# A change to a kernel

A Trainium2 kernel in Tile for eight cores. Each change is traced through the code before it is run; then its result is given, and at the end why.

## The inputs

From the reference program:

~~~python
D_MODEL = 2048
BATCH = 1
SEQ = 512
DEPTH = 1
GLA_HEADS = 4
GLA_DK = D_MODEL // 16
GLA_DV = D_MODEL // 8
GLA_KEY_WIDTH = GLA_HEADS * GLA_DK
GLA_VAL_WIDTH = GLA_HEADS * GLA_DV
GLA_GATE_RANK = 16
GLA_TAU = 16.0
GLA_CHUNK = 64
CONV_WIDTH = D_MODEL // 2
CONV_KERNEL = 31
MIX_WIDTH = GLA_VAL_WIDTH + CONV_WIDTH
IN_WIDTH = 2 * GLA_KEY_WIDTH + 2 * GLA_VAL_WIDTH + GLA_GATE_RANK + 2 * CONV_WIDTH
SPLIT_Q = GLA_KEY_WIDTH
SPLIT_K = 2 * GLA_KEY_WIDTH
SPLIT_V = 2 * GLA_KEY_WIDTH + GLA_VAL_WIDTH
SPLIT_R = 2 * GLA_KEY_WIDTH + 2 * GLA_VAL_WIDTH
SPLIT_A = 2 * GLA_KEY_WIDTH + 2 * GLA_VAL_WIDTH + GLA_GATE_RANK
PEER_HEADS = 8
PEER_NKEYS = 128
PEER_EXPERTS = PEER_NKEYS * PEER_NKEYS
PEER_QDIM = 256
PEER_TOPK = 16
PEER_BLOCK = 128
LN_EPS = 1e-5
DEEPNORM_ALPHA = (2.0 * DEPTH) ** 0.25
DEEPNORM_BETA = (8.0 * DEPTH) ** -0.25
kernel_name = "hymba_gla_conformer_peer_deepnorm"
_drawn_inputs = setup_float32
def setup_float32(seed: int = 0) -> dict:
    key = jax.random.key(0)
    ks = jax.random.split(key, 20)
    def nrm(k, shape, scale):
        return jax.random.normal(k, shape, jnp.float32) * scale
    return {
        "x": nrm(ks[0], (BATCH, SEQ, D_MODEL), 1.0),
        "w_in": nrm(ks[1], (DEPTH, D_MODEL, IN_WIDTH), D_MODEL ** -0.5),
        "w_a2": nrm(ks[2], (DEPTH, GLA_GATE_RANK, GLA_KEY_WIDTH), GLA_GATE_RANK ** -0.5),
        "b_a": nrm(ks[3], (DEPTH, GLA_KEY_WIDTH), 0.1),
        "gla_norm_g": 1.0 + nrm(ks[4], (DEPTH, GLA_VAL_WIDTH), 0.02),
        "conv_w": nrm(ks[5], (DEPTH, CONV_KERNEL, CONV_WIDTH), CONV_KERNEL ** -0.5),
        "conv_b": nrm(ks[6], (DEPTH, CONV_WIDTH), 0.02),
        "conv_ln_g": 1.0 + nrm(ks[7], (DEPTH, CONV_WIDTH), 0.02),
        "conv_ln_b": nrm(ks[8], (DEPTH, CONV_WIDTH), 0.02),
        "w_out": nrm(ks[9], (DEPTH, MIX_WIDTH, D_MODEL), DEEPNORM_BETA * MIX_WIDTH ** -0.5),
        "ln1_g": 1.0 + nrm(ks[10], (DEPTH, D_MODEL), 0.02),
        "ln1_b": nrm(ks[11], (DEPTH, D_MODEL), 0.02),
        "w_q": nrm(ks[12], (DEPTH, D_MODEL, PEER_HEADS * PEER_QDIM), D_MODEL ** -0.5),
        "sub_k1": nrm(ks[13], (DEPTH, PEER_HEADS, PEER_NKEYS, PEER_QDIM // 2), (PEER_QDIM // 2) ** -0.5),
        "sub_k2": nrm(ks[14], (DEPTH, PEER_HEADS, PEER_NKEYS, PEER_QDIM // 2), (PEER_QDIM // 2) ** -0.5),
        "u_tab": nrm(ks[15], (DEPTH, PEER_EXPERTS, D_MODEL), D_MODEL ** -0.5),
        "v_tab": nrm(ks[16], (DEPTH, PEER_EXPERTS, D_MODEL), DEEPNORM_BETA),
        "ln2_g": 1.0 + nrm(ks[17], (DEPTH, D_MODEL), 0.02),
        "ln2_b": nrm(ks[18], (DEPTH, D_MODEL), 0.02),
    }
def setup_float32(seed=0):
    import zlib
    import numpy as np
    out = dict(_drawn_inputs(seed))
    spreads = {}
    factors = {'gla_norm_g': 3.402,
     'conv_ln_g': 2.992,
     'conv_ln_b': 3.311,
     'ln2_g': 2.824,
     'ln2_b': 2.842}
    for name, (base, spread) in spreads.items():
        noise = np.random.default_rng([zlib.crc32(name.encode()), seed]).standard_normal(out[name].shape)
        drawn = base * np.exp(spread * noise) if base else spread * noise
        out[name] = __import__('jax').numpy.asarray(drawn.astype(out[name].dtype))
    for name, factor in factors.items():
        out[name] = (out[name] * factor).astype(out[name].dtype)
    return out
def setup_inputs():
    return {k: jnp.asarray(v).astype(jnp.bfloat16) for k, v in setup_float32(0).items()}
~~~

## The kernel

This version passes the check below.

~~~python
from contextlib import ExitStack
import ml_dtypes
import numpy as np
import concourse.bass as bass
from concourse import mybir
BF = mybir.dt.bfloat16
F32 = mybir.dt.float32
U32 = mybir.dt.uint32
U16 = mybir.dt.uint16
ALU = mybir.AluOpType
ACT = mybir.ActivationFunctionType
GRP = [list(range(8))]
ALPHA = 2.0 ** 0.25
EPS = 1e-5
T = 512
NB = 2
TB = T // NB
NT = TB // 128
NCH = TB // 64
TC = TB // 8
ALLC = ("core_a", "core_b", "hbm")
HEAD = ("core_a", "core_b")
def input_shard_spec():
    return {
        "w_a2": (None, None, HEAD),
        "b_a": (None, HEAD),
        "gla_norm_g": (None, ALLC),
        "conv_w": (None, None, ALLC),
        "conv_b": (None, ALLC),
        "conv_ln_g": (None, ALLC),
        "conv_ln_b": (None, ALLC),
        "w_q": (None, None, ALLC),
        "sub_k1": (None, ALLC, None, None),
        "sub_k2": (None, ALLC, None, None),
        "u_tab": (None, ALLC, None),
        "v_tab": (None, ALLC, None),
    }
def bf_table():
    p = np.arange(128)
    t = np.zeros((128, 528), np.float32)
    t[:, 0:128] = np.eye(128)
    t[:, 128:256] = p[None, :]
    t[:, 256:384] = (p[:, None] <= p[None, :]) & (p[:, None] // 64 == p[None, :] // 64)
    t[:8, 384:512] = np.arange(8)[:, None] == (p[None, :] % 8)
    t[:, 512:528] = np.arange(16)[None, :]
    return t.astype(ml_dtypes.bfloat16)
def f32_table():
    p = np.arange(128)
    t = np.zeros((128, 384), np.float32)
    t[:, 0:128] = (p[:, None] // 8 == p[None, :] // 8) / 8.0
    t[:, 128:384] = (np.arange(256) % 64 != 0)[None, :]
    return t
def pair_table():
    t = np.zeros((8, 8, 128), np.float32)
    for c in range(8):
        for r in range(8):
            if r // 2 == c // 2:
                t[c, r, :] = 1.0 / 256.0
    return t.astype(ml_dtypes.bfloat16)
def kernel(tc, ins, outs):
    nc = tc.nc
    V, S, P, TE = nc.vector, nc.scalar, nc.gpsimd, nc.tensor
    SP = nc.sync
    out = outs[0]
    es = ExitStack()
    with es:
        es.enter_context(nc.allow_non_contiguous_dma(reason="strided loads"))
        es.enter_context(nc.allow_low_precision(reason="bf16 operands"))
        ET = mybir.EngineType
        es.enter_context(tc.manual_schedule(engines={ET.PE, ET.Activation, ET.DVE, ET.Pool, ET.SP}))
        ps = es.enter_context(tc.psum_pool(name="ps", bufs=8))
        P0 = es.enter_context(tc.sbuf_pool(name="p0", bufs=1))
        pu_cm = tc.sbuf_pool(name="pu", bufs=1, side="right")
        PU = pu_cm.__enter__()
        pm_cm = tc.sbuf_pool(name="pm", bufs=1)
        PM = pm_cm.__enter__()
        def bank(dt=F32, shape=(128, 512), name="mm"):
            return ps.tile(list(shape), dt, name=name, tag="mm")
        S.preload_act_table_set("natural_log_exp_and_others")
        psp = nc.sync.partition_id()
        pac = nc.scalar.partition_id()
        pvv = nc.vector.partition_id()
        engs = [nc.sync, nc.sync, nc.scalar, nc.scalar]
        pids = [psp, psp, pac, pac]
        table = {"cur": "exp"}
        def use(name):
            if table["cur"] != name:
                table["cur"] = name
                S.preload_act_table_set("natural_log_exp_and_others" if name == "exp" else "gelu_and_others")
        x = ins["x"][0]
        w_in = ins["w_in"][0]
        w_inv = w_in.rearrange("(q j r) c -> q r j c", q=4, j=16, r=32)
        xT = PM.tile([128, 16, T], BF, name="xT")
        w_cc = P0.tile([128, 16, 2, 128], BF, name="w_cc", tag="wa")
        w_qk = P0.tile([128, 16, 2, 128], BF, name="w_qk", tag="wb")
        w_vr = PM.tile([128, 16, 2, 128], BF, name="w_vr")
        w_a = P0.tile([128, 2, 16], BF, name="w_a")
        diag = PM.tile([128, 31, 128], BF, name="diag")
        c2 = PM.tile([128, 32 + T], BF, name="c2")
        w_o = P0.tile([128, 2, 16, 4, 32], BF, name="w_o")
        cb = P0.tile([128, 528], BF, name="cb")
        cf = P0.tile([128, 384], F32, name="cf")
        cw = PM.tile([31, 128], BF, name="cw")
        cwt = PM.tile([128, 32], BF, name="cwt")
        w_a2 = P0.tile([128, 128], BF, name="w_a2")
        small = P0.tile([128, 8], BF, name="small")
        smf = P0.tile([128, 8], F32, name="smf")
        ln1 = P0.tile([128, 2, 2], BF, name="ln1")
        ln1f = P0.tile([128, 2, 2], F32, name="ln1f")
        pairw = P0.tile([8, 128], BF, name="pairw")
        subk = PM.tile([128, 2, 128], BF, name="subk")
        subT = P0.tile([128, 2, 128], BF, name="subT")
        cmask = P0.tile([128, 128], U16, name="cmask")
        onec = P0.tile([128, 1], BF, name="onec")
        o1024 = P0.tile([8, 128], BF, name="o1024")
        o2048 = P0.tile([8, 128], BF, name="o2048")
        scm = P0.tile([128, NT, 128], BF, name="scm")
        xmy = P0.tile([128, 2, T], BF, name="xmy")
        hn = P0.tile([128, 4, 2, 128], BF, name="hn")
        HT0 = P0.tile([128, 8, 2, TB], BF, name="HT0")
        HT = [HT0, None]
        idb = cb[:, 0:128]
        iob = cb[:, 128:256]
        selb = cb[0:8, 384:512]
        ba, glag, convb, clg, clb = (smf[:, i:i + 1] for i in range(5))
        xst = [[PU.tile([128, 4, 512], BF, name="xs", tag="stage", bufs=4) for _ in range(2)] for _ in range(NB)]
        def load_x(b):
            for h in range(2):
                for q in range(4):
                    engs[q].dma_start(
                        out=xst[b][h][32 * q:32 * q + 32, :, :],
                        in_=x[b * TB + 128 * h:b * TB + 128 * h + 128, 512 * q:512 * q + 512].rearrange("(g c) f -> c g f", c=32),
                    )
        def load_w(t, g, lo, z, div):
            for q in range(4):
                o = pids[q]
                o = o * 128 if div == 1 else (o & 6) * 64
                engs[q].dma_start(
                    out=t[32 * q:32 * q + 32, :, g, :],
                    in_=w_inv[q, :, :, lo:lo + z][:, :, bass.ds(o, 128)],
                )
        P.memset(onec[:], 1.0)
        P.memset(o1024[:], 1.0 / 1024)
        P.memset(o2048[:], 1.0 / 2048)
        P.memset(scm[:], 0.0)
        P.memset(c2[:, 0:32], 0.0)
        load_x(0)
        load_w(w_cc, 1, 4112, 1024, 1)
        engs = [SP] * 4
        pids = [psp] * 4
        SP.dma_start(out=cw[:], in_=ins["conv_w"][0])
        SP.dma_start(out=cb[:], in_=nc.inline_tensor(bf_table(), name="bf_tab")[:, :])
        load_w(w_cc, 0, 3088, 1024, 1)
        for q in range(4):
            SP.dma_start(
                out=w_a[32 * q:32 * q + 32],
                in_=w_in[512 * q:512 * q + 512, 3072:3088][bass.ds(psp * 64, 64), :].rearrange("(m r) z -> r m z", m=2),
            )
        load_w(w_qk, 0, 0, 512, 2)
        SP.dma_start(out=w_a2[:], in_=ins["w_a2"][0].unsqueeze(0).to_broadcast([8, 16, 128]))
        SP.dma_start(out=small[:, 0:1], in_=ins["b_a"][0].rearrange("(p o) -> p o", o=1))
        SP.dma_start(out=cf[:], in_=nc.inline_tensor(f32_table(), name="f32_tab")[:, :])
        load_w(w_qk, 1, 512, 512, 2)
        for i, n in enumerate(["gla_norm_g", "conv_b", "conv_ln_g", "conv_ln_b"]):
            SP.dma_start(out=small[:, i + 1:i + 2], in_=ins[n][0].rearrange("(p o) -> p o", o=1))
        load_x(1)
        load_w(w_vr, 0, 1024, 1024, 1)
        load_w(w_vr, 1, 2048, 1024, 1)
        ptab = nc.inline_tensor(pair_table(), name="pair_tab")
        SP.dma_start(out=pairw[:], in_=ptab[bass.ds(psp, 1), :, :].rearrange("o r m -> (o r) m"))
        u = ins["u_tab"][0]
        uT = [PU.tile([128, 16, 128], BF, name=f"uT{i}") for i in range(16)]
        upend = []
        def load_u(i):
            st = PU.tile([128, 4, 512], BF, name="us", tag="stage", bufs=4)
            for q in range(4):
                SP.dma_start(
                    out=st[32 * q:32 * q + 32],
                    in_=u[128 * i:128 * i + 128, 512 * q:512 * q + 512].rearrange("(g c) f -> c g f", c=32),
                )
            for g in range(4):
                upend.append((i, g, st))
        ustate = {"next": 0}
        def prefetch(n=1):
            for _ in range(n):
                if ustate["next"] < 16:
                    load_u(ustate["next"])
                    ustate["next"] += 1
        def fill(n):
            for _ in range(n):
                if not upend:
                    return
                i, g, st = upend.pop(0)
                V.transpose(uT[i][:, :, 32 * g:32 * g + 32], st[:, g, :])
                if g == 3:
                    prefetch()
        prefetch(2)
        wos = PM.tile([128, 16, 4, 64], BF, name="wos")
        wov = wos[:]
        for q in range(4):
            SP.dma_start(
                out=wov[:, :, q, :],
                in_=ins["w_out"][0, :, 512 * q:512 * q + 512].rearrange("(k p) x -> p k x", p=128)[:, :, bass.ds(psp * 64, 64)],
            )
        prefetch(2)
        for i, n in enumerate(["ln1_g", "ln1_b"]):
            for q in range(4):
                SP.dma_start(
                    out=ln1[32 * q:32 * q + 32, i, :],
                    in_=ins[n][0, 512 * q:512 * q + 512][bass.ds(psp * 64, 64)].rearrange("(m r) -> r m", m=2),
                )
        SP.dma_start(out=subk[:, 0, :], in_=ins["sub_k1"][0, 0])
        SP.dma_start(out=subk[:, 1, :], in_=ins["sub_k2"][0, 0])
        def allgather(dst, src, pat, **kw):
            with tc.collective(replica_groups=GRP, shared_outs=[dst], sems=1) as cc:
                inc = cc.remote_dma_broadcast_einops(dst, src, remote_sem=cc.sems[0], repeat=pat, **kw)
                cc.wait_inc(cc.sems[0], inc, acquire=[dst])
        def alltoall(dst, src, pat, **kw):
            with tc.collective(replica_groups=GRP, shared_outs=[dst], sems=1) as cc:
                inc = cc.remote_dma_broadcast_einops(dst, src, remote_sem=cc.sems[0], rearrange=pat, **kw)
                cc.wait_inc(cc.sems[0], inc, acquire=[dst])
        def acc16(o, lhs, rhs):
            for j in range(16):
                TE.matmul(o, lhs(j), rhs(j), start=(j == 0), stop=(j == 15))
        def tmp(shape, dt, tag, bufs=1, pool=None):
            return (pool or PM).tile(shape, dt, name=tag, tag=tag, bufs=bufs)
        def lt(shape, dt, tag, bufs=1):
            return P0.tile(shape, dt, name=tag, tag=tag, bufs=bufs)
        def fl(t):
            return t[:].rearrange("p n c -> p (n c)")
        def stats_send(pst):
            st = lt([1, 2, 512], BF, "st")
            S.copy(st[:, 0, :], pst[0:1, :])
            V.tensor_tensor(st[:, 1, :], pst[0:1, :], st[:, 0, :], op=ALU.subtract)
            ST = lt([8, 2, 512], BF, "ST")
            allgather(ST[:].rearrange("r a f -> r (a f)"), st[:].rearrange("r a f -> r (a f)"), "R p f -> S (R p) f")
            return ST
        def stats_bc(ST, weights):
            bc = bank(name="bc")
            for a in range(2):
                TE.matmul(bc[:], weights, ST[:, a, :], start=(a == 0), stop=(a == 1))
            return bc
        def stats_var(bc, eps):
            var = lt([128, TB], F32, "var")
            S.activation(var[:], bc[:, 0:TB], ACT.Square)
            mu = lt([128, TB], F32, "mu")
            S.copy(mu[:], bc[:, 0:TB])
            V.scalar_tensor_tensor(var[:], var[:], -1.0, bc[:, TB:2 * TB], op0=ALU.mult, op1=ALU.add)
            V.tensor_scalar(var[:], var[:], 0.0, eps, op0=ALU.max, op1=ALU.add)
            use("exp")
            S.activation(var[:], var[:], ACT.Ln)
            rs = lt([128, TB], F32, "rs")
            S.activation(rs[:], var[:], ACT.Exp, scale=-0.5)
            return mu, rs
        def sigmoid_of(src):
            e = tmp([128, TB], F32, "sg", 2)
            S.activation(e[:], src, ACT.Exp, scale=-1.0)
            V.tensor_scalar(e[:], e[:], 1.0e18, None, op0=ALU.min)
            S.activation(e[:], e[:], ACT.Ln, bias=1.0)
            S.activation(e[:], e[:], ACT.Exp, scale=-1.0)
            return e
        C = [dict() for _ in range(NB)]
        glast = {"S": None}
        def xt_dve(b):
            t0 = b * TB
            for h in range(2):
                for j in range(0, 16, 8):
                    V.transpose(
                        xT[:, j:j + 8, t0 + 128 * h:t0 + 128 * h + 128].rearrange("p j (g c) -> p g j c", c=32),
                        xst[b][h][:, :, 32 * j:32 * j + 256].rearrange("p g (j c) -> p g j c", c=32),
                    )
        def xr(b):
            return lambda j: xT[:, j, b * TB:b * TB + TB]
        def own_x(b):
            V.tensor_copy(xmy[:, :, b * TB:b * TB + TB], xT[:, bass.ds(pvv * 2, 2), b * TB:b * TB + TB])
        def cg_proj(b):
            pcg = bank()
            acc16(pcg[:, 0:TB], lambda j: w_cc[:, j, 1, :], xr(b))
            C[b]["pcg"] = pcg
        def cv_proj(b):
            t0 = b * TB
            pcv = bank()
            acc16(pcv[:, 0:TB], lambda j: w_cc[:, j, 0, :], xr(b))
            e = sigmoid_of(C[b]["pcg"][:, 0:TB])
            V.tensor_tensor(c2[:, 32 + t0:32 + t0 + TB], pcv[:, 0:TB], e[:], op=ALU.mult)
        def a_part(b):
            pa = bank()
            for m in range(2):
                TE.matmul(pa[0:16, 0:TB], w_a[:, m, :], xmy[:, m, b * TB:b * TB + TB], start=(m == 0), stop=(m == 1))
            asb = tmp([16, TB], BF, "asb")
            S.copy(asb[:], pa[0:16, 0:TB])
            C[b]["asb"] = asb
        def a_send(b):
            asb = C[b]["asb"]
            A = tmp([128, TB], BF, "A")
            allgather(A[:], asb[:], "R p f -> S (R p) f")
            C[b]["A"] = A
        def q_proj(b):
            pqk = bank()
            acc16(pqk[:, 0:TB], lambda j: w_qk[:, j, 0, :], xr(b))
            C[b]["pqk"] = pqk
        def k_proj(b):
            pqk = C[b]["pqk"]
            acc16(pqk[:, TB:2 * TB], lambda j: w_qk[:, j, 1, :], xr(b))
        def conv_mm(b):
            t0 = b * TB
            pc = bank()
            for k in range(31):
                o = 32 + t0 + k - 30
                TE.matmul(pc[:, 0:TB], diag[:, k, :], c2[:, o:o + TB], start=(k == 0), stop=(k == 30))
            yc = tmp([128, 2, TB], BF, "yc", 2)
            S.activation(yc[:, 0, :], pc[:, 0:TB], ACT.Identity, bias=convb)
            S.activation(yc[:, 1, :], pc[:, 0:TB], ACT.Square, bias=convb)
            C[b]["yc"] = yc
        def conv_stats(b):
            pst = bank()
            TE.matmul(pst[0:1, :], onec[:], C[b]["yc"][:].rearrange("p a t -> p (a t)"), start=True, stop=True)
            C[b]["cST"] = stats_send(pst)
        def z_mm(b):
            pz = bank()
            TE.matmul(pz[:, 0:TB], w_a2[:], C[b]["A"][:], start=True, stop=True)
            C[b]["pz"] = pz
        def gates(b):
            pz = C[b]["pz"]
            ab = tmp([128, TB], F32, "ab")
            S.activation(ab[:], pz[:, 0:TB], ACT.Abs, bias=ba)
            la = tmp([128, TB], F32, "la")
            V.tensor_scalar(la[:], pz[:, 0:TB], ba, 0.0, op0=ALU.add, op1=ALU.min)
            S.activation(ab[:], ab[:], ACT.Exp, scale=-1.0)
            S.activation(ab[:], ab[:], ACT.Ln, bias=1.0)
            V.tensor_tensor(la[:], la[:], ab[:], op=ALU.subtract)
            B = tmp([128, NCH, 64], F32, "B")
            V.tensor_tensor_scan(fl(B), cf[:, 128:128 + TB], la[:], 0.0, op0=ALU.mult, op1=ALU.add)
            E = [tmp([128, TB], F32, f"E{i}") for i in range(4)]
            S.activation(E[3][:], fl(B), ACT.Exp, scale=1.0 / 16)
            D3 = tmp([128, NCH, 64], F32, "D3")
            V.tensor_tensor(D3[:], B[:, :, 63:64].to_broadcast([128, NCH, 64]), B[:], op=ALU.subtract)
            S.activation(E[2][:], fl(D3), ACT.Exp, scale=1.0 / 16)
            D1 = tmp([128, NCH, 64], F32, "D1")
            V.tensor_tensor(D1[:], B[:], B[:, :, 32:33].to_broadcast([128, NCH, 64]), op=ALU.subtract)
            S.activation(E[1][:], fl(D1), ACT.Exp, scale=-1.0 / 16)
            S.activation(E[0][:], fl(D1), ACT.Exp, scale=1.0 / 16)
            pqk = C[b]["pqk"]
            kl = tmp([128, TB], BF, "kl")
            V.tensor_tensor(kl[:], pqk[:, TB:2 * TB], E[2][:], op=ALU.mult)
            kin = tmp([128, TB], BF, "kin")
            V.tensor_tensor(kin[:], pqk[:, TB:2 * TB], E[1][:], op=ALU.mult)
            sc = 128.0 ** -0.5
            qin = tmp([128, TB], BF, "qin")
            V.scalar_tensor_tensor(qin[:], pqk[:, 0:TB], sc, E[0][:], op0=ALU.mult, op1=ALU.mult)
            qb = tmp([128, TB], BF, "qb")
            V.scalar_tensor_tensor(qb[:], pqk[:, 0:TB], sc, E[3][:], op0=ALU.mult, op1=ALU.mult)
            C[b].update(E4=E[3], kl=kl, kin=kin, qin=qin, qb=qb)
        def v_proj(b):
            t0 = b * TB
            pv = bank()
            for n in range(NT):
                acc16(pv[:, 128 * n:128 * n + 128], lambda j: xT[:, j, t0 + 128 * n:t0 + 128 * n + 128], lambda j: w_vr[:, j, 0, :])
            vsb = tmp([128, NT, 128], BF, "vsb")
            S.copy(vsb[:].rearrange("p n d -> p (n d)"), pv[:, 0:TB])
            C[b]["vsb"] = vsb
        def r_proj(b):
            pr = bank()
            acc16(pr[:, 0:TB], lambda j: w_vr[:, j, 1, :], xr(b))
            C[b]["pr"] = pr
        def r_gate(b):
            pr = C[b]["pr"]
            e = sigmoid_of(pr[:, 0:TB])
            sr = tmp([128, TB], F32, "sr")
            V.scalar_tensor_tensor(sr[:], pr[:, 0:TB], glag, e[:], op0=ALU.mult, op1=ALU.mult)
            C[b]["sr"] = sr
        def gla_mid(b):
            c = C[b]
            pt = bank(BF, (128, 1024))
            for n in range(NT):
                TE.transpose(pt[:, 128 * n:128 * n + 128], c["kl"][:, 128 * n:128 * n + 128], idb)
            kln = tmp([128, NT, 128], BF, "kln")
            S.copy(kln[:].rearrange("p n d -> p (n d)"), pt[:, 0:TB])
            psc = bank()
            for n in range(NT):
                sl = slice(128 * n, 128 * n + 128)
                TE.matmul(psc[:, sl], c["kin"][:, sl], c["qin"][:, sl], start=True, stop=True)
            for n in range(NT):
                V.copy_predicated(scm[:, n, :], cmask[:], psc[:, 128 * n:128 * n + 128])
            c["kln"] = kln
        def gla_mid_b(b):
            c = C[b]
            kln = c["kln"]
            pkvs = [bank(), bank()]
            for n in range(NCH):
                pkv = pkvs[n % 2]
                h = 64 * (n % 2)
                TE.matmul(pkv[:, 64 * (n - n % 2):64 * (n - n % 2) + 128], kln[h:h + 64, n // 2, :], c["vsb"][h:h + 64, n // 2, :], start=True, stop=True)
            Sb = []
            for n in range(NCH):
                gn = b * NCH + n
                if gn > 0:
                    sb = tmp([128, 128], BF, "Sb", NCH + 1)
                    S.copy(sb[:], glast["S"][:])
                    Sb.append(sb)
                else:
                    Sb.append(None)
                Sn = tmp([128, 128], F32, "Sst", 3)
                pk = pkvs[n % 2][:, 64 * (n - n % 2):64 * (n - n % 2) + 128]
                if gn == 0:
                    V.tensor_copy(Sn[:], pk)
                else:
                    V.scalar_tensor_tensor(Sn[:], glast["S"][:], c["E4"][:, 64 * n + 63:64 * n + 64], pk, op0=ALU.mult, op1=ALU.add)
                glast["S"] = Sn
            c["Sb"] = Sb
        def gla_out(b):
            c = C[b]
            po = bank()
            for n in range(NT):
                sl = slice(128 * n, 128 * n + 128)
                last = 2 * n + 1
                TE.matmul(po[:, sl], c["vsb"][:, n, :], scm[:, n, :], start=True, stop=False)
                for h in range(2):
                    m = 2 * n + h
                    if c["Sb"][m] is None:
                        continue
                    TE.matmul(po[:, 64 * m:64 * m + 64], c["Sb"][m][:], c["qb"][:, 64 * m:64 * m + 64], start=False, stop=(h == 1))
            og = tmp([128, 2, TB], BF, "og")
            S.activation(og[:, 1, :], po[:, 0:TB], ACT.Square)
            S.copy(og[:, 0, :], po[:, 0:TB])
            c["po"], c["og"] = po, og
        def gla_stats(b):
            pst = bank()
            TE.matmul(pst[0:1, :], onec[:], C[b]["og"][:].rearrange("p a t -> p (a t)"), start=True, stop=True)
            C[b]["gST"] = stats_send(pst)
        def conv_ln(b):
            c = C[b]
            bc = stats_bc(c["cST"], o1024[:])
            mu, rs = stats_var(bc, EPS)
            zc = tmp([128, TB], F32, "zc")
            V.tensor_tensor(zc[:], c["yc"][:, 0, :], mu[:], op=ALU.subtract)
            V.tensor_tensor(zc[:], zc[:], rs[:], op=ALU.mult)
            S.activation(zc[:], zc[:], ACT.Identity, scale=clg, bias=clb)
            e = sigmoid_of(zc[:])
            ml = lt([128, TB], BF, "mlc")
            V.tensor_tensor(ml[:], zc[:], e[:], op=ALU.mult)
            c["mlc"] = ml
        def mc_send(b):
            c = C[b]
            ml = c["mlc"]
            M = lt([128, 8, TB], BF, "Mc")
            allgather(M[:], ml[:], "R p t -> S p R t")
            c["Mc"] = M
        def gla_ln(b):
            c = C[b]
            bc = stats_bc(c["gST"], pairw[:])
            mu, rs = stats_var(bc, EPS)
            osb = tmp([128, TB], F32, "osb")
            V.tensor_tensor(osb[:], c["po"][:, 0:TB], mu[:], op=ALU.subtract)
            V.tensor_tensor(osb[:], osb[:], c["sr"][:], op=ALU.mult)
            ml = lt([128, TB], BF, "mlg")
            V.tensor_tensor(ml[:], osb[:], rs[:], op=ALU.mult)
            M = lt([128, 8, TB], BF, "Mg")
            allgather(M[:], ml[:], "R p t -> S p R t")
            c["Mg"] = M
        def w_o_copy():
            for m in range(2):
                V.tensor_copy(w_o[:, m, :, :, :], wov[:, :, :, 32 * m:32 * m + 32])
        def op_half(b, a):
            c = C[b]
            if a == 1:
                c["py"] = [bank(), bank()]
            M = c["Mc"] if a else c["Mg"]
            for m in range(2):
                for r in range(8):
                    kb = r + 8 * a
                    TE.matmul(c["py"][m][:, 0:TB], w_o[:, m, kb, :, :].rearrange("p q r -> p (q r)"), M[:, r, :], start=(a == 1 and r == 0), stop=(a == 0 and r == 7))
        def op_stats(b):
            c = C[b]
            t0 = b * TB
            yf = lt([128, 2, TB], F32, "yf")
            pst = bank()
            ybs = []
            for m in range(2):
                V.scalar_tensor_tensor(yf[:, m, :], c["py"][m][:, 0:TB], 1.0 / ALPHA, xmy[:, m, t0:t0 + TB], op0=ALU.mult, op1=ALU.add)
                yb = lt([128, 2, TB], BF, "yb", 2)
                S.activation(yb[:, 1, :], yf[:, m, :], ACT.Square)
                S.copy(yb[:, 0, :], yf[:, m, :])
                ybs.append(yb)
            for m in range(2):
                TE.matmul(pst[0:1, :], onec[:], ybs[m][:].rearrange("p a t -> p (a t)"), start=(m == 0), stop=(m == 1))
            c["yST"] = stats_send(pst)
            c["yf"] = yf
        def ln1_send(b):
            c = C[b]
            bc = stats_bc(c["yST"], o2048[:])
            mu, rs = stats_var(bc, EPS / (ALPHA * ALPHA))
            yf = c["yf"]
            hown = lt([128, 2, TB], BF, "hown")
            for m in range(2):
                V.tensor_tensor(yf[:, m, :], yf[:, m, :], mu[:], op=ALU.subtract)
            for m in range(2):
                V.tensor_tensor(yf[:, m, :], yf[:, m, :], rs[:], op=ALU.mult)
                S.activation(hown[:, m, :], yf[:, m, :], ACT.Identity, scale=ln1f[:, 0, m:m + 1], bias=ln1f[:, 1, m:m + 1])
            if b == 1:
                HT[1] = P0.tile([128, 8, 2, TB], BF, name="HT1", tag="wb")
            c["hown"] = hown
        def h_send(b):
            allgather(HT[b][:], C[b]["hown"][:], "R p m t -> S p R m t")
        def h_rows(b):
            pt = bank(BF, (128, 1024))
            for n in range(NT):
                for m in range(2):
                    TE.transpose(pt[:, 256 * n + 128 * m:256 * n + 128 * m + 128], C[b]["hown"][:, m, 128 * n:128 * n + 128], idb)
            S.mul(hn[:, b * NT:b * NT + NT, :, :].rearrange("p n m c -> p (n m c)"), pt[:, 0:512], ALPHA)
        xt_dve(0)
        own_x(0)
        cg_proj(0)
        cv_proj(0)
        pcw = bank(BF, (128, 1024))
        TE.transpose(pcw[:, 0:31], cw[:], idb[0:31, 0:31])
        S.copy(cwt[:, 0:31], pcw[:, 0:31])
        def mk_diag(eng, lo, hi):
            eng.tensor_tensor(
                diag[:, lo:hi, :],
                idb.unsqueeze(1).to_broadcast([128, hi - lo, 128]),
                cwt[:, lo:hi].unsqueeze(2).to_broadcast([128, hi - lo, 128]),
                op=ALU.mult,
            )
        a_part(0)
        a_send(0)
        mk_diag(P, 0, 11)
        mk_diag(V, 11, 31)
        q_proj(0)
        z_mm(0)
        V.tensor_copy(smf[:, 0:1], small[:, 0:1])
        k_proj(0)
        gates(0)
        V.tensor_copy(smf[:, 1:5], small[:, 1:5])
        V.tensor_copy(cmask[:], cb[:, 256:384])
        conv_mm(0)
        xt_dve(1)
        own_x(1)
        gla_mid(0)
        v_proj(0)
        conv_stats(0)
        gla_mid_b(0)
        r_proj(0)
        cg_proj(1)
        fill(4)
        gla_out(0)
        cv_proj(1)
        r_gate(0)
        gla_stats(0)
        a_part(1)
        a_send(1)
        q_proj(1)
        conv_ln(0)
        mc_send(0)
        fill(2)
        k_proj(1)
        gla_ln(0)
        w_q = P0.tile([128, 16, 256], BF, name="w_q", tag="wa")
        wqv = ins["w_q"][0].rearrange("(q j r) c -> q r j c", q=4, j=16, r=32)
        for q in range(4):
            SP.dma_start(out=w_q[32 * q:32 * q + 32], in_=wqv[q])
        w_o_copy()
        conv_mm(1)
        z_mm(1)
        fill(4)
        gates(1)
        op_half(0, 1)
        op_half(0, 0)
        op_stats(0)
        gla_mid(1)
        v_proj(1)
        conv_stats(1)
        gla_mid_b(1)
        fill(4)
        V.tensor_copy(ln1f[:], ln1[:])
        r_proj(1)
        ln1_send(0)
        h_send(0)
        gla_out(1)
        r_gate(1)
        fill(4)
        gla_stats(1)
        conv_ln(1)
        mc_send(1)
        fill(4)
        for z in range(2):
            pt = bank(BF, (128, 1024))
            TE.transpose(pt[:, 0:128], subk[:, z, :], idb)
            V.tensor_copy(subT[:, z, :], pt[:, 0:128])
        gla_ln(1)
        fill(4)
        pm_cm.__exit__(None, None, None)
        PV = es.enter_context(tc.sbuf_pool(name="pv", bufs=1, reuse_waits="tile"))
        def gt(shape, dt, tag, bufs=1):
            return PV.tile(shape, dt, name=tag, tag=tag, bufs=bufs)
        act = [PV.tile([128, 16, TB], BF, name=f"act{b}") for b in range(NB)]
        def g_q(b):
            c = C[b]
            Hb = HT[b]
            q12 = gt([128, 2, TB], BF, "q12")
            for z in range(2):
                pq = bank()
                acc16(pq[:, 0:TB], lambda j: w_q[:, j, 128 * z:128 * z + 128], lambda j: Hb[:, j // 2, j % 2, :])
                S.copy(q12[:, z, :], pq[:, 0:TB])
            c["q12"] = q12
        def g_s(b):
            c = C[b]
            s = gt([128, NT, 2, 128], F32, "s")
            for n in range(NT):
                psc = bank()
                sl = slice(128 * n, 128 * n + 128)
                for z in range(2):
                    TE.matmul(psc[:, 128 * z:128 * z + 128], c["q12"][:, z, sl], subT[:, z, :], start=True, stop=True)
                S.copy(s[:, n, :, :].rearrange("p z k -> p (z k)"), psc[:, 0:256])
            c["s"] = s
        def g_topk(b):
            c = C[b]
            s = c["s"]
            N = range(NT)
            v16 = gt([128, NT, 2, 16], F32, "v16")
            ix = gt([128, NT, 2, 16], U16, "ix")
            mr = [gt([128, 256], F32, "mr", 4) for _ in range(4)]
            for z in range(2):
                for n in N:
                    V.max(v16[:, n, z, 0:8], s[:, n, z, :])
                for n in N:
                    V.match_replace(mr[2 * z + n][:, 0:128], v16[:, n, z, 0:8], s[:, n, z, :], -3.0e38)
                for n in N:
                    V.max(v16[:, n, z, 8:16], mr[2 * z + n][:, 0:128])
            cand = gt([128, NT, 16, 16], F32, "cand")
            for n in N:
                V.tensor_tensor(cand[:, n], v16[:, n, 0, :].unsqueeze(2).to_broadcast([128, 16, 16]), v16[:, n, 1, :].unsqueeze(1).to_broadcast([128, 16, 16]), op=ALU.add)
            cfs = [cand[:, n].rearrange("p a b -> p (a b)") for n in N]
            for z in range(2):
                for n in N:
                    V.max_index(ix[:, n, z, 0:8], v16[:, n, z, 0:8], s[:, n, z, :])
                    V.max_index(ix[:, n, z, 8:16], v16[:, n, z, 8:16], mr[2 * z + n][:, 0:128])
            ixf = gt([128, NT, 2, 16], BF, "ixf")
            V.tensor_copy(ixf[:], ix[:])
            c16 = gt([128, NT, 16], F32, "c16")
            pos = gt([128, NT, 16], U16, "pos")
            nm = gt([128, NT, 2], F32, "nm")
            ex = gt([128, NT, 16], F32, "ex")
            mc = [gt([128, 256], F32, "mr", 4) for _ in N]
            for n in N:
                V.max(c16[:, n, 0:8], cfs[n])
            for n in N:
                V.match_replace(mc[n][:], c16[:, n, 0:8], cfs[n], -3.0e38)
            for n in N:
                V.max(c16[:, n, 8:16], mc[n][:])
                V.tensor_scalar(nm[:, n, 0:1], c16[:, n, 0:1], -1.0, None, op0=ALU.mult)
            use("exp")
            for n in N:
                S.activation(ex[:, n, :], c16[:, n, :], ACT.Exp, bias=nm[:, n, 0:1], accum_out=nm[:, n, 1:2])
            for n in N:
                V.max_index(pos[:, n, 0:8], c16[:, n, 0:8], cfs[n])
                V.max_index(pos[:, n, 8:16], c16[:, n, 8:16], mc[n][:])
            hl = gt([128, 2, NT, 16], U16, "hl")
            V.tensor_scalar(hl[:, 0], pos[:], 4, None, op0=ALU.logical_shift_right)
            V.tensor_scalar(hl[:, 1], pos[:], 15, None, op0=ALU.bitwise_and)
            hlf = gt([128, 2, NT, 16], BF, "hlf")
            V.tensor_copy(hlf[:], hl[:])
            L = gt([128, NT, 3, 16], BF, "L")
            V.reciprocal(nm[:, :, 1:2], nm[:, :, 1:2])
            for n in N:
                eq = gt([128, 2, 16, 16], BF, "eq", 1)
                V.tensor_tensor(eq[:], hlf[:, :, n, :].unsqueeze(3).to_broadcast([128, 2, 16, 16]), cb[:, 512:528].unsqueeze(1).unsqueeze(1).to_broadcast([128, 2, 16, 16]), op=ALU.is_equal)
                V.tensor_tensor(eq[:], eq[:], ixf[:, n].unsqueeze(2).to_broadcast([128, 2, 16, 16]), op=ALU.mult)
                V.tensor_reduce(L[:, n, 0:2, :], eq[:], axis=mybir.AxisListType.X, op=ALU.add)
                V.tensor_scalar(L[:, n, 2, :], ex[:, n, :], nm[:, n, 1:2], None, op0=ALU.mult)
            c["L"] = L
        def g_send(b):
            c = C[b]
            pl = bank(BF, (128, 1024))
            for n in range(NT):
                for z in range(3):
                    TE.transpose(pl[0:16, z * TB + 128 * n:z * TB + 128 * n + 128], c["L"][:, n, z, :], idb)
            Ls = gt([16, 3, TB], BF, "Ls")
            S.copy(Ls[:].rearrange("p z t -> p (z t)"), pl[0:16, 0:3 * TB])
            G3 = gt([128, 3, TC], BF, "G3")
            alltoall(G3[:], Ls[:], "R k z (S t) -> S (R k) z t")
            Gf = gt([128, TC], F32, "Gf")
            P.tensor_copy(Gf[:], G3[:, 1, :])
            c["G3"], c["Gf"] = G3, Gf
            c["Ws"] = gt([128, 8, 16, TC], BF, "Ws")
        TG = 8
        def g_hot(b, t):
            c = C[b]
            G3 = c["G3"]
            oA = gt([128, TG, 128], BF, "oA", 2)
            oB = gt([128, TG, 128], BF, "oB", 2)
            io = iob.unsqueeze(1).to_broadcast([128, TG, 128])
            def bc(z):
                return G3[:, z, t * TG:t * TG + TG].unsqueeze(2).to_broadcast([128, TG, 128])
            V.tensor_tensor(oA[:], io, bc(0), op=ALU.is_equal)
            for s in range(TG):
                P.tensor_scalar(oB[:, s, :], iob, c["Gf"][:, t * TG + s:t * TG + s + 1], None, op0=ALU.is_equal)
            V.tensor_tensor(oA[:], oA[:], bc(2), op=ALU.mult)
            c["hot", t] = (oA, oB)
        def g_w(b, t):
            c = C[b]
            oA, oB = c["hot", t]
            for h in range(0, TG, 4):
                pw = bank()
                for k in range(4):
                    TE.matmul(pw[:, 128 * k:128 * k + 128], oB[:, h + k, :], oA[:, h + k, :], start=True, stop=True)
                S.copy(
                    c["Ws"][:, :, :, TG * t + h:TG * t + h + 4].rearrange("p c i t -> p (c i) t"),
                    pw[:].rearrange("p (t c) -> p c t", t=4),
                )
        def g_wsend(b):
            c = C[b]
            Wd = gt([128, 8, 16, TC], BF, "Wd")
            alltoall(Wd[:].rearrange("p r i t -> p r (i t)"), c["Ws"][:].rearrange("p r i t -> p r (i t)"), "R p S f -> S p R f")
            c["Wd"] = Wd
        def p4(b, i):
            pa = bank()
            acc16(pa[:, 0:TB], lambda j: uT[i][:, j, :], lambda j: HT[b][:, j // 2, j % 2, :])
            use("gelu")
            S.activation(act[b][:, i, :], pa[:, 0:TB], ACT.Gelu)
        def weigh(b, i):
            a = act[b][:, i, :].rearrange("p (r t) -> p r t", r=8)
            V.tensor_tensor(a, a, C[b]["Wd"][:, :, i, :], op=ALU.mult)
        vt = ins["v_tab"][0]
        vs = []
        def load_v(pool, lo, hi):
            for i in range(lo, hi):
                t = pool.tile([128, 2048], BF, name=f"v{i}")
                vs.append(t)
                SP.dma_start(out=t[:], in_=vt[128 * i:128 * i + 128, :])
        g_q(0)
        h_rows(0)
        g_s(0)
        op_half(1, 1)
        op_half(1, 0)
        fill(2)
        op_stats(1)
        fill(4)
        NV1 = 3
        p4(0, 0)
        p4(0, 1)
        ln1_send(1)
        h_send(1)
        fill(2)
        g_topk(0)
        for i in range(2, 6):
            p4(0, i)
        h_rows(1)
        g_q(1)
        g_s(1)
        g_send(0)
        fill(8)
        p4(0, 6)
        p4(0, 7)
        g_hot(0, 0)
        g_hot(0, 1)
        p4(1, 0)
        fill(4)
        p4(1, 1)
        g_w(0, 0)
        g_hot(0, 2)
        p4(1, 2)
        fill(4)
        p4(1, 3)
        g_w(0, 1)
        g_hot(0, 3)
        p4(1, 4)
        fill(4)
        p4(1, 5)
        g_w(0, 2)
        fill(64)
        p4(1, 6)
        p4(1, 7)
        g_w(0, 3)
        g_wsend(0)
        g_topk(1)
        load_v(PV, 0, NV1)
        for i in range(8, 16):
            p4(0, i)
        g_send(1)
        g_hot(1, 0)
        p4(1, 8)
        p4(1, 9)
        for i in range(16):
            weigh(0, i)
        p4(1, 10)
        g_hot(1, 1)
        p4(1, 11)
        g_w(1, 0)
        g_hot(1, 2)
        p4(1, 12)
        g_w(1, 1)
        g_hot(1, 3)
        p4(1, 13)
        p4(1, 14)
        g_w(1, 2)
        p4(1, 15)
        pu_cm.__exit__(None, None, None)
        P5 = es.enter_context(tc.sbuf_pool(name="p5", bufs=1, side="right", reuse_waits="tile"))
        load_v(P5, NV1, 16)
        gb = P5.tile([8, 2, 256], BF, name="gb")
        for i, n in enumerate(["ln2_g", "ln2_b"]):
            SP.dma_start(out=gb[:, i, :], in_=ins[n][0].rearrange("(b f) -> b f", b=8))
        g2 = P5.tile([128, 2, 256], F32, name="g2")
        def p5_const():
            pgb = bank()
            TE.matmul(pgb[:], selb, gb[:].rearrange("p a f -> p (a f)"), start=True, stop=True)
            S.copy(g2[:].rearrange("p a f -> p (a f)"), pgb[:])
        D = [dict() for _ in range(4)]
        def p5_mm(tt):
            b, n = tt // NT, tt % NT
            part = P5.tile([128, 2048], BF, name="part", tag="part", bufs=2)
            for q in range(4):
                pp = bank()
                for i in range(16):
                    TE.matmul(pp[:], act[b][:, i, 128 * n:128 * n + 128], vs[i][:, 512 * q:512 * q + 512], start=(i == 0), stop=(i == 15))
                if q % 2 == 0:
                    S.copy(part[:, 512 * q:512 * q + 512], pp[:])
                else:
                    V.tensor_copy(part[:, 512 * q:512 * q + 512], pp[:])
            for m in range(2):
                pview = part[:].rearrange("t (q c m r) -> t q c m r", q=4, c=8, m=2)[:, :, bass.ds(pvv, 1), m, :].rearrange("t q o r -> t q (o r)")
                V.tensor_tensor(pview, pview, hn[:, tt, m, :].rearrange("t (q r) -> t q r", q=4), op=ALU.add)
            Q = P5.tile([128, 8, 256], BF, name="Q", tag="Q", bufs=2)
            alltoall(Q[:], part[:], "R (S a) (b f) -> S (a b) R f", sizes={"a": 16, "b": 8})
            D[tt]["Q"] = Q
        def p5_out(tt):
            Q = D[tt]["Q"]
            pz = bank()
            for r in range(8):
                TE.matmul(pz[:, 0:256], idb, Q[:, r, :], start=(r == 0), stop=(r == 7))
            bn = P5.tile([128, 6], F32, name="bn", tag="bn", bufs=2)
            V.bn_stats(bn[:], pz[:, 0:256])
            mv = P5.tile([128, 2], F32, name="mv", tag="mv", bufs=2)
            V.bn_aggr(mv[:], bn[:])
            m2 = P5.tile([128, 1], F32, name="m2", tag="m2", bufs=2)
            V.tensor_tensor(m2[:], mv[:, 0:1], mv[:, 0:1], op=ALU.mult)
            V.tensor_tensor(mv[:, 1:2], mv[:, 1:2], m2[:], op=ALU.add)
            pm = bank()
            TE.matmul(pm[:, 0:2], cf[:, 0:128], mv[:], start=True, stop=True)
            ms = P5.tile([128, 4], F32, name="ms", tag="ms", bufs=2)
            V.tensor_copy(ms[:, 0:2], pm[:, 0:2])
            V.tensor_tensor(ms[:, 2:3], ms[:, 0:1], ms[:, 0:1], op=ALU.mult)
            V.tensor_tensor(ms[:, 1:2], ms[:, 1:2], ms[:, 2:3], op=ALU.subtract)
            V.tensor_scalar(ms[:, 1:2], ms[:, 1:2], 0.0, EPS, op0=ALU.max, op1=ALU.add)
            use("exp")
            S.activation(ms[:, 1:2], ms[:, 1:2], ACT.Ln)
            ta = P5.tile([128, 256], F32, name="ta", tag="ta", bufs=1)
            V.scalar_tensor_tensor(ta[:], pz[:, 0:256], ms[:, 0:1], g2[:, 0, :], op0=ALU.subtract, op1=ALU.mult)
            S.activation(ms[:, 3:4], ms[:, 1:2], ACT.Exp, scale=-0.5)
            O = P5.tile([128, 256], BF, name="O", tag="O", bufs=1)
            V.scalar_tensor_tensor(O[:], ta[:], ms[:, 3:4], g2[:, 1, :], op0=ALU.mult, op1=ALU.add)
            OG = P0.tile([128, 8, 256], BF, name="OG", tag="Mc" if tt % 2 else "Mg")
            allgather(OG[:], O[:], "R p f -> S p R f")
            SP.dma_start(
                out=out[0, 128 * tt:128 * tt + 128, :].rearrange("(s a) (b f) -> (a b) s f", a=16, b=8),
                in_=OG[:],
            )
        p5_const()
        p5_mm(0)
        g_w(1, 3)
        g_wsend(1)
        for i in range(16):
            weigh(1, i)
        p5_mm(1)
        p5_out(0)
        p5_mm(2)
        p5_out(1)
        p5_mm(3)
        p5_out(2)
        p5_out(3)
~~~

## The check

Each version is built for the chip and then run in the instruction-level simulator with its race detector on. The run must end, and the outputs must be finite and agree with the reference within bounds. A version can fail by a data race, a semaphore race, a deadlock, NaN or inf, wrong values, a read of memory that it has not written, or a refusal by the build. The simulator fills memory that was never written with NaN and refuses most reads of bytes that still belong to an earlier tile. Tile gives a tile its slot at its first write; tiles of one tag take their slots in the order in which the code first writes them, while other ready work may be reordered; a deadlock over slots is found when the kernel is built.

## Change 1, to the kernel above

~~~diff
--- before.py
+++ after.py
@@ -226,13 +226,15 @@
             return (pool or PM).tile(shape, dt, name=tag, tag=tag, bufs=bufs)
         def lt(shape, dt, tag, bufs=1):
             return P0.tile(shape, dt, name=tag, tag=tag, bufs=bufs)
+        lt0 = lt
         def fl(t):
             return t[:].rearrange("p n c -> p (n c)")
-        def stats_send(pst):
-            st = lt([1, 2, 512], BF, "st")
+        def stats_send(pst, nm=""):
+            lt = tmp if nm else lt0
+            st = lt([1, 2, 512], BF, "st" + nm)
             S.copy(st[:, 0, :], pst[0:1, :])
             V.tensor_tensor(st[:, 1, :], pst[0:1, :], st[:, 0, :], op=ALU.subtract)
-            ST = lt([8, 2, 512], BF, "ST")
+            ST = lt([8, 2, 512], BF, "ST" + nm)
             allgather(ST[:].rearrange("r a f -> r (a f)"), st[:].rearrange("r a f -> r (a f)"), "R p f -> S (R p) f")
             return ST
         def stats_bc(ST, weights):
@@ -315,7 +317,7 @@
         def conv_stats(b):
             pst = bank()
             TE.matmul(pst[0:1, :], onec[:], C[b]["yc"][:].rearrange("p a t -> p (a t)"), start=True, stop=True)
-            C[b]["cST"] = stats_send(pst)
+            C[b]["cST"] = stats_send(pst, "c")
         def z_mm(b):
             pz = bank()
             TE.matmul(pz[:, 0:TB], w_a2[:], C[b]["A"][:], start=True, stop=True)
@@ -427,7 +429,7 @@
         def gla_stats(b):
             pst = bank()
             TE.matmul(pst[0:1, :], onec[:], C[b]["og"][:].rearrange("p a t -> p (a t)"), start=True, stop=True)
-            C[b]["gST"] = stats_send(pst)
+            C[b]["gST"] = stats_send(pst, "g")
         def conv_ln(b):
             c = C[b]
             bc = stats_bc(c["cST"], o1024[:])
@@ -541,17 +543,16 @@
         conv_stats(0)
         gla_mid_b(0)
         r_proj(0)
+        conv_ln(0)
+        mc_send(0)
         cg_proj(1)
-        fill(4)
         gla_out(0)
+        r_gate(0)
         cv_proj(1)
-        r_gate(0)
         gla_stats(0)
         a_part(1)
         a_send(1)
         q_proj(1)
-        conv_ln(0)
-        mc_send(0)
         fill(2)
         k_proj(1)
         gla_ln(0)
@@ -560,8 +561,8 @@
         for q in range(4):
             SP.dma_start(out=w_q[32 * q:32 * q + 32], in_=wqv[q])
         w_o_copy()
+        z_mm(1)
         conv_mm(1)
-        z_mm(1)
         fill(4)
         gates(1)
         op_half(0, 1)
@@ -569,20 +570,20 @@
         op_stats(0)
         gla_mid(1)
         v_proj(1)
+        fill(3)
+        V.tensor_copy(ln1f[:], ln1[:])
+        ln1_send(0)
+        h_send(0)
         conv_stats(1)
         gla_mid_b(1)
-        fill(4)
-        V.tensor_copy(ln1f[:], ln1[:])
         r_proj(1)
-        ln1_send(0)
-        h_send(0)
         gla_out(1)
         r_gate(1)
-        fill(4)
+        fill(2)
         gla_stats(1)
         conv_ln(1)
         mc_send(1)
-        fill(4)
+        fill(2)
         for z in range(2):
             pt = bank(BF, (128, 1024))
             TE.transpose(pt[:, 0:128], subk[:, z, :], idb)
@@ -729,21 +730,22 @@
                 vs.append(t)
                 SP.dma_start(out=t[:], in_=vt[128 * i:128 * i + 128, :])
         g_q(0)
+        NV1 = 3
+        p4(0, 0)
         h_rows(0)
         g_s(0)
+        fill(2)
+        p4(0, 1)
         op_half(1, 1)
         op_half(1, 0)
-        fill(2)
         op_stats(1)
         fill(4)
-        NV1 = 3
-        p4(0, 0)
-        p4(0, 1)
+        p4(0, 2)
         ln1_send(1)
         h_send(1)
-        fill(2)
+        fill(4)
         g_topk(0)
-        for i in range(2, 6):
+        for i in range(3, 6):
             p4(0, i)
         h_rows(1)
         g_q(1)
~~~

### Trace

1. The diff, hunk by hunk.
   - `stats_send` gains `nm`. With a suffix it takes its tiles through `tmp`, in pool `pm`, under tags `stc`, `STc`, `stg`, `STg`. Without one it uses `lt0`, in pool `p0`, tags `st`, `ST`.
   - `conv_stats` passes "c" and `gla_stats` passes "g". `op_stats` is unchanged.
   - `conv_ln(0)` and `mc_send(0)` move up behind `r_proj(0)`, a `fill(4)` goes, and `r_gate(0)` moves before `cv_proj(1)`.
   - `z_mm(1)` moves before `conv_mm(1)`.
   - `ln1_send(0)` and `h_send(0)` move before `conv_stats(1)`. The fills there become 3, 2 and 2.
   - In the expert phase, `p4(0, 0)`, `p4(0, 1)` and `p4(0, 2)` move and the fills change.

2. Is the name `lt` inside `stats_send` bound before use? `lt = tmp if nm else lt0` makes it local, and `lt0 = lt` captured the outer function. Both accept `(shape, dt, tag)`. It closes at `lt0 = lt`.

3. Who writes the new tiles? `S.copy(st[:, 0, :], ...)` and the `V.tensor_tensor` into `st[:, 1, :]` fill all of `st`. The allgather fills all eight rows of `ST`, and `stats_bc` reads `ST[:, a, :]` after `wait_inc(..., acquire=[dst])`. `cST` and `gST` are read by `conv_ln` and `gla_ln`, both before `pm_cm.__exit__`. No read comes before a write here.

4. Does the larger `pm` pool fit? `PM` sits above `P0` on one side, and `PU` is open on the right until after the last `p4`. All three are open together during the mixing phase, so their bytes per partition add.

5. `P0`, in bytes:
   - `wa`, `wb`, `w_o`, `HT0`: 4 × 8192 = 32768.
   - `w_a` 64, `cb` 1056, `cf` 1536, `w_a2` 256: total 35680.
   - `small`, `smf`, `ln1`, `ln1f` padded to 32 each, 128; `pairw` 256: 36064.
   - `subT` 512, `cmask` 256, `onec` 32, `o1024` and `o2048` 512, `scm` 512: 37888.
   - `xmy` 2048, `hn` 2048: 41984.
   - `st` 2048, `ST` 2048, `var`, `mu`, `rs` 3072, `mlc` and `mlg` 1024, `Mc` and `Mg` 8192, `yf` 2048, `yb` 2 × 1024, `hown` 1024: 21504.
   - Sum 63488. `op_stats` still uses `st` and `ST`, so these do not go away. `OG` shares `Mc`/`Mg`, and `w_q` and `HT1` share `wa` and `wb`.

6. `PM` before the change:
   - `xT` 16384, `w_vr` 8192, `diag` 31 × 256 = 7936, `c2` 1088, `cw` 256, `cwt` 64, `subk` 512, `wos` 8192: 42624.
   - `sg` 2048, `asb` 512, `A` 512, `yc` 2048: 5120.
   - `ab`, `la`, `B` 3072; `E0` to `E3` 4096; `D3`, `D1` 2048; `kl`, `kin`, `qin`, `qb` 2048: 11264.
   - `vsb` 512, `sr` 1024, `kln` 512, `Sb` 5 × 256 = 1280, `Sst` 3 × 512 = 1536, `og`, `zc`, `osb` 3072: 7936.
   - Sum 42624 + 24320 = 66944.

7. `PU`: `stage` 4 × 4096 = 16384 and sixteen `uT` of 4096 = 65536, sum 81920.

8. Before the change, 63488 + 66944 + 81920 = 212352. The Trainium skill's SBUF page gives 224 KiB active less a 16 KiB DMA-descriptor scratch, about 208 KiB or 212992 bytes. The passing version fits with 640 bytes left.

9. After the change, `[1, 2, 512]` and `[8, 2, 512]` in bf16 take 2 × 512 × 2 = 2048 bytes each on every partition, however few rows they hold. Four new tags with one buffer each add 8192. `PM` becomes 75136 and the total 220544, which is 7552 bytes over 212992. Could a shorter lifetime save it? The tags are distinct, so each has its own slot, and `PU` stays entered until `pu_cm.__exit__`. Nothing in the diff shrinks another tile. Could the scratch be absent? The printed code does not change it. As a cross-check, the later phase has `PV` at about 66656 bytes with `NV1 = 3`, total about 212064. A fourth `v` tile of 4096 would pass 208 KiB, which agrees with that limit.

10. Do the PSUM banks still suffice? After `r_proj(0)`, `pr` is live. `conv_ln(0)` adds `bc` and frees it. `cg_proj(1)` adds `pcg`, `gla_out(0)` adds `po`, and `r_gate(0)` and `cv_proj(1)` free `pr` and `pcg`. At most four of eight are held. With `z_mm(1)` early, `pqk`, `pz` and the `pc` of `conv_mm(1)` make three. Banks close.

11. Can `conv_ln(0)` run that early? It needs `cST` from `conv_stats(0)`, `yc` from `conv_mm(0)` and `smf[:, 1:5]`, copied after `gates(0)`. All precede it. `z_mm(1)` needs `A`, gathered in `a_send(1)`, which depends on nothing behind it on TensorE. No cycle appears.

12. Is each `uT[i]` complete before its `p4`? Fills up to `g_q(0)` are 2 + 4 + 3 + 2 + 2 + 4 = 17, so `uT[0]` to `uT[3]` (16 blocks) are done for `p4(0, 0)`. Then 2 + 4 gives 23 for `p4(0, 2)`, and 4 more gives 27, six whole tiles, for `p4(0, 5)`. `fill(8)` gives 35, which covers index 7. `fill(64)` finishes before `p4(0, 8)`. The order holds.

13. `ln1_send(0)` before `conv_stats(1)`: `yST` comes from `op_stats(0)` and `ln1f` is copied just ahead. `st`/`ST` now serve `op_stats` alone, so no reuse is stretched.

14. The reordering closes everywhere. What remains is space: four 2048-byte tags in a pool stack with 640 bytes spare. Forecast: the build finds no room for the pools and refuses the kernel before any instruction runs. The remaining doubt is the exact usable limit and how the pools are packed.

Verdict before the run: the build refuses it (chance of passing: 12 in 100).

### Result

The version was refused by the build.

~~~text
ValueError: Not enough space for pool "pm" with 73.375 kb per partition, max_allocated=0 in MemoryType.SB. There was 65.84375 kb per partition left
Pool allocated at kernel.py:89
~~~

## Trying a fix

Step 9 found it: "pm" asks 73.375 kb, 75136 bytes, against 65.84375 kb, 67424 bytes, left. The four suffixed tags add 8192 and overrun by 7712. Separate ST slots must cost nothing: tags `yf` and `Mg` are idle then; one `st` suffices for staging.

~~~diff
--- before.py
+++ after.py
@@ -227,13 +227,11 @@
         def lt(shape, dt, tag, bufs=1):
             return P0.tile(shape, dt, name=tag, tag=tag, bufs=bufs)
-        lt0 = lt
         def fl(t):
             return t[:].rearrange("p n c -> p (n c)")
-        def stats_send(pst, nm=""):
-            lt = tmp if nm else lt0
-            st = lt([1, 2, 512], BF, "st" + nm)
+        def stats_send(pst, tag="ST"):
+            st = lt([1, 2, 512], BF, "st")
             S.copy(st[:, 0, :], pst[0:1, :])
             V.tensor_tensor(st[:, 1, :], pst[0:1, :], st[:, 0, :], op=ALU.subtract)
-            ST = lt([8, 2, 512], BF, "ST" + nm)
+            ST = lt([8, 2, 512], BF, tag)
             allgather(ST[:].rearrange("r a f -> r (a f)"), st[:].rearrange("r a f -> r (a f)"), "R p f -> S (R p) f")
             return ST
@@ -318,5 +316,5 @@
             pst = bank()
             TE.matmul(pst[0:1, :], onec[:], C[b]["yc"][:].rearrange("p a t -> p (a t)"), start=True, stop=True)
-            C[b]["cST"] = stats_send(pst, "c")
+            C[b]["cST"] = stats_send(pst, "yf")
         def z_mm(b):
             pz = bank()
@@ -430,5 +428,5 @@
             pst = bank()
             TE.matmul(pst[0:1, :], onec[:], C[b]["og"][:].rearrange("p a t -> p (a t)"), start=True, stop=True)
-            C[b]["gST"] = stats_send(pst, "g")
+            C[b]["gST"] = stats_send(pst, "Mg")
         def conv_ln(b):
             c = C[b]
~~~

`pm` returns to 66944 bytes, 480 below the room left, and `p0` does not grow, since each gathered tile is no larger than its tag's slot. `conv_ln(b)` reads `cST` before `op_stats(b)` writes `yf`, and `ln1_send(0)` ends before `conv_stats(1)`. `gla_ln(b)` reads `gST` before filling `Mg`, and `op_half(0, 0)` ends before `gla_stats(1)`. The risk is an ordering fault in the moved phases that the refusal hid. Chance of passing: 83 in 100.

The patched version passed the check.

The run confirms that the build finds room and that the reordering passes with `cST` and `gST` in tags `yf` and `Mg`; the patched version was not run on a chip. The patch cures the fault. It gives up the separate `stc` and `stg` and ties the gathered statistics to the last uses of `yf` and `Mg`. "must cost nothing" is slightly too strong: 480 bytes were spare, though that is less than one new slot of 2048 bytes. No run tested one moved line alone.

## Why change 1 failed

The rule comes from the message: a pool must fit in the space left when it is laid out beside the pools open with it. A tile of one or eight rows takes its bytes on all 128 partitions. Before the change every statistics tile used `st` and `ST` in `p0`, so `pm` stayed 480 bytes under its remainder. The reordering plays no part.

On a chip. The build refuses this version, so no program exists and nothing reaches a chip.

The trace in hindsight. Steps 6 and 9 decided it, with the sum 75136. Step 8's "640 bytes left" is false: the message leaves room for only 480 more than the old `pm`. Step 9's "7552 bytes over" should be 7712, and step 14 repeats "640 bytes spare". All three rest on the rounded figure of about 208 KiB. Nothing printed explains the 160 missing bytes; whether they belong to the usable limit or to the packing stays open. The patched version keeps the moved lines of steps 10 to 13 and passed, so no second fault showed. Step 13's remark that `st` and `ST` serve `op_stats` alone no longer holds there for `st`.

To carry over. When a change gives tiles new tags, more buffers or larger shapes while the memory is nearly full, count each tag's largest per-partition bytes times its buffers, whatever its row count, sum this over all pools open at the same time, and treat the approximate usable limit as an upper guess.
